# A change to a kernel

A Trainium2 kernel in raw Bass. Each change is traced through the code before it is run; then its result is given, and at the end why.

## The inputs

From the reference program:

~~~python
D_MODEL = 1024
BATCH = 1
SEQ = 1024
DEPTH = 1
DEC_BATCH = 1
DEC_SEQ = 64
PAST_LEN = 512
CHUNK = 64
CONV_W = 4
D_RNN = 1024
RG_BLOCKS = 8
RG_BW = D_RNN // RG_BLOCKS
RG_C = 8.0
D_ML = 2 * D_MODEL
H_ML = 8
DH_IN = D_ML // H_ML
DK = 128
DV = 256
D_FF = 4 * D_MODEL
EPS = 1e-6
IN_SIZES = (D_RNN, D_RNN, D_ML, D_ML, H_ML, H_ML, D_MODEL, D_MODEL)
D_IN_TOTAL = 2 * D_RNN + 2 * D_ML + 2 * H_ML + 2 * D_MODEL
kernel_name = 'hawk_mlstm_parallel_streaming_step'
~~~

The reference program's inputs, by name, type and shape:

~~~text
x_prompt: float32 [1, 1024, 1024]
x_sample: float32 [1, 64, 1024]
state_rglru_conv: float32 [1, 1, 3, 1024]
state_rglru_h: float32 [1, 1, 1024]
state_mlstm_conv: float32 [1, 1, 3, 2048]
state_mlstm_C: float32 [1, 1, 8, 256, 128]
state_mlstm_n: float32 [1, 1, 8, 128]
state_mlstm_m: float32 [1, 1, 8]
norm_mix: float32 [1, 1024]
w_in: float32 [1, 1024, 8208]
b_if: float32 [1, 16]
conv_rglru_w: float32 [1, 4, 1024]
conv_rglru_b: float32 [1, 1024]
rglru_wa: float32 [1, 8, 128, 128]
rglru_ba: float32 [1, 1024]
rglru_wx: float32 [1, 8, 128, 128]
rglru_bx: float32 [1, 1024]
rglru_lambda: float32 [1, 1024]
conv_mlstm_w: float32 [1, 4, 2048]
conv_mlstm_b: float32 [1, 2048]
mlstm_wq: float32 [1, 8, 256, 128]
mlstm_wk: float32 [1, 8, 256, 128]
mlstm_wv: float32 [1, 8, 256, 256]
w_branch_a: float32 [1, 1024, 1024]
w_branch_b: float32 [1, 2048, 1024]
w_out: float32 [1, 1024, 1024]
norm_mlp: float32 [1, 1024]
w_mlp_up: float32 [1, 1024, 4096]
w_mlp_down: float32 [1, 4096, 1024]
norm_final: float32 [1024]
~~~

## The kernel

This version passes the check below. Parts that the changes do not touch are left out, as marked.

~~~python
from contextlib import ExitStack
import numpy as np
import concourse.bass as bass
from concourse import mybir
F32 = mybir.dt.float32
F32R = mybir.dt.float32r
ACT = mybir.ActivationFunctionType
ALU = mybir.AluOpType
P = 128
D_MODEL = 1024
SEQ = 1024
DEC_SEQ = 64
CONV_W = 4
TAIL = CONV_W - 1
HEADS = 8
# ... lines 16 to 22 left out
KB = D_MODEL // P
# ... lines 24 to 26 left out
COLS = SAMPLE0 + DEC_SEQ
TILES = 3
TW = COLS // TILES
BANK = 512
CH = 128
NCH = SEQ // CH + 1
KEY0 = [CH * c for c in range(NCH - 1)] + [COLS - CH]
COL0 = [CH * c for c in range(NCH - 1)] + [SAMPLE0]
VW = DV + 1
CLEN = [CH] * (NCH - 1) + [DEC_SEQ]
CHUNK = 512
W_RG = 0
W_GATES = W_RG + 5 * KB
W_AO = W_GATES + 2
W_X0 = W_AO + 4 * KB
W_HEAD = W_X0 + 4
PER_HEAD = 14
W_GB = W_HEAD + PER_HEAD * HEADS - 4
# ... lines 45 to 48 left out
A_RG, B_RG = 1, 1
A_G = A_RG + 2 * KB
B_G = B_RG + 2 * KB
A_AO, B_AO = A_G + 1, B_G
A_X0, B_X0 = A_AO + KB, B_AO + KB
A_HD, B_HD = A_X0 + 1, B_X0 + 1
A_GB, B_GB = A_HD + 8 * HEADS - 1, B_HD + 8 * HEADS - 1
# ... lines 56 to 59 left out
S_ID = 0
# ... lines 61 to 63 left out
S_ML = S_RG + 8 * 13
S_GAIN = S_ML + 16 * 8
S_N0 = S_GAIN + 24
S_BIF = S_N0 + 8
S_M0 = S_BIF + 1
# ... lines 69 to 75 stand in the diff
def build(nc, x_t, small_d, rowmask_d, w_d, c0_d, rows_d, mixa_d, y_d, conv_d, hlast_d, c_d, n_d, m_d):
    outer = ExitStack()
    sb_in = lambda st, name, shape, dt=F32: st.enter_context(nc.sbuf_tensor(name, shape, dt))
    sb = lambda name, shape, dt=F32: sb_in(outer, name, shape, dt)
    sem = lambda name: outer.enter_context(nc.semaphore(name))
    ps = outer.enter_context(nc.psum_tensor("ps", [P, 8, BANK], F32))
    slot_a, slot_b = ps[:, 0:3, 0:TW], ps[:, 3:6, 0:TW]
    slots = [slot_a, slot_b]
    u_hi = sb("u_hi", [P, KB, COLS], F32R)
    u_lo = sb("u_lo", [P, KB, COLS], F32R)
    acc = sb("acc", [P, KB, COLS])
    w_raw = sb("w_raw", [P, 2, CHUNK])
    w_hi = sb("w_hi", [P, 2, CHUNK], F32R)
    w_lo = sb("w_lo", [P, 2, CHUNK], F32R)
    small = sb("small", [P, S_COLS])
# ... lines 91 to 103 stand in the diff
    mso = sb("mso", [HEADS, 2])
    with ExitStack() as st:
        p0 = sb_in(st, "p0", [P, 4, COLS])
    with ExitStack() as st:
        ya_hi = sb_in(st, "ya_hi", [P, KB, COLS], F32R)
        ya_lo = sb_in(st, "ya_lo", [P, KB, COLS], F32R)
# ... lines 110 to 130 stand in the diff
        tmp = sb_in(st, "tmp", [P, 4, COLS])
    kz = bc[:, 2, :]
    vt3 = vt[:].rearrange("p (c v) -> p c v", v=VW)
    conv1, conv2 = vt[:, 0:COLS], vt[:, COLS:2 * COLS]
    s_small, s_rowmask, s_raw0, s_raw1 = sem("small_in"), sem("rowmask_in"), sem("raw0_in"), sem("raw1_in")
    s_raw = [s_raw0, s_raw1]
    s_x = [sem(f"x_in{j}") for j in range(KB)]
    s_whi, s_wlo = sem("chunk_hi"), sem("chunk_split")
# ... lines 139 to 172 stand in the diff
    h_acc = sem("mixer_added")
    h_r, h_hi, h_s, h_lo = sem("hid_relu"), sem("hid_hi"), sem("hid_sq"), sem("hid_lo")
    f_sq, f_ssum, f_y = sem("final_squared"), sem("final_ssum"), sem("final_y")
    block = outer.enter_context(nc.Block())
    def as3(ap):
        return ap.rearrange("p (a b) -> p a b", a=TILES)
    def blk(t, n):
# ... lines 180 to 185 stand in the diff
        return small[:, bass.ds(n + S_GAIN + KB, 1)]
    def a_up(g, half):
        return (A_ML if isinstance(g, int) and g == 0 else A_ML + 1, B_ML)[half] + 8 * g
    def loop(eng, n, body):
        with eng.Fori(0, n) as i:
            body(i)
    @block.sync
    def _(sp):
        sp.dma_start(small[:], small_d).then_inc(s_small, 16)
# ... lines 195 to 198 left out
        def more(i):
            for c in range(2):
                src = w_d[bass.ds(sp.snap(2 * i + 2 + c), 1)].rearrange("a p m -> p (a m)")
                sp.wait_ge(s_wlo, 2 * i + c + 1)
                sp.dma_start(w_raw[:, c, :], src).then_inc(s_raw[c], 16)
# ... lines 204 to 211 left out
        sp.wait_ge(w_dve, ROWS_DVE)
# ... lines 213 to 219 left out
    def _(pool):
# ... lines 221 to 224 left out
        def split(c, j, first):
# ... lines 226 to 230 left out
            nc.gpsimd.tensor_tensor(w_lo[:, c, :], w_raw[:, c, :], w_hi[:, c, :].bitcast(F32),
                                    ALU.subtract).then_inc(s_wlo, 1)
# ... lines 233 to 239 left out
    def _(pe):
        def product(slot, blocks, rhs_hi, rhs_lo, before=None, done=None):
            last_k = len(blocks) - 1
            for k, (chunk, ws, off, last) in enumerate(blocks):
                if chunk is not None:
                    pe.wait_ge(s_wlo, chunk + 1)
                if before is not None:
                    before(k)
                hi, lo = w_hi[:, ws, off:off + P], w_lo[:, ws, off:off + P]
                for n, (w, r) in enumerate(((hi, rhs_hi), (hi, rhs_lo), (lo, rhs_hi))):
                    for t in range(TILES):
                        mm = nc.tensor.matmul(slots[slot][:, t, :], w, r(k)[:, t * TW:(t + 1) * TW],
                                              start=(k == 0 and n == 0), stop=(k == last_k and n == 2))
                if last:
                    mm.then_inc(s_chunk, 1)
                elif k == last_k and done is not None:
                    mm.then_inc(done, 1)
# ... lines 257 to 259 left out
            return [(c, 1 - ws, off, last) for c, ws, off, last in full(chunk)]
        U = (lambda k: u_hi[:, k, :], lambda k: u_lo[:, k, :])
        def norm_sum(src, wait):
            wait()
# ... lines 264 to 289 stand in the diff
            pe.wait_ge(s_drB, B_AO + n)
            product(1, full(W_AO + 4 * n), *U)
            pe.wait_ge(s_drA, A_AO + n)
            product(0, full(W_AO + 4 * n + 2), lambda k: ya_hi[:, k, :], lambda k: ya_lo[:, k, :],
                    before=lambda k: pe.wait_ge(r_ylo, k + 1 + FREE))
        loop(pe, KB, ao)
        pe.wait_ge(w_dve, ROWS_DVE)
        pe.wait_ge(w_act, ROWS_ACT)
        for r, row in enumerate((EE, MASK)):
            for c in range(NCH):
                o = (r * NCH + c) * HEADS
                mm = nc.tensor.transpose(ps[:, 6, o:o + HEADS], acc[0:HEADS, row, KEY0[c]:KEY0[c] + CH],
                                         small[0:HEADS, S_ID:S_ID + HEADS])
        mm.then_inc(w_tr, 1)
        def xm(chunk, a, b):
            pe.wait_ge(s_drA, a)
            product(0, full(chunk), *U)
            pe.wait_ge(s_drB, b)
            product(1, full(chunk + 2), *U)
        xm(W_X0, A_X0, B_X0)
        pe.wait_ge(w_colz, 1)
        def head(h, last):
            c0, a0, b0 = W_HEAD + PER_HEAD * h, A_HD + 8 * h, B_HD + 8 * h
            C = (lambda k: xc_hi[:, k, :], lambda k: xc_lo[:, k, :])
            pe.wait_ge(s_drA, a0)
            product(0, [(c0, 0, 0, False), (None, 0, P, False)], *C,
                    before=lambda k: pe.wait_ge(m_clo, 2 * h + k + 1), done=s_k_mm)
            pe.wait_ge(s_drB, b0)
            product(1, [(None, 0, 2 * P, False), (None, 0, 3 * P, True)], *C)
            pe.wait_ge(s_wlo, c0 + 2)
            pe.wait_ge(s_drA, a0 + 1)
            for c in range(NCH):
# ... lines 322 to 325 left out
                for cb in range(2):
                    wv_hi, wv_lo = (w[:, 1, cb * DV:(cb + 1) * DV] for w in (w_hi, w_lo))
                    x_hi, x_lo = (x[:, cb, k0:k0 + CH] for x in (xm_hi, xm_lo))
                    for n, (l, r) in enumerate(((x_hi, wv_hi), (x_hi, wv_lo), (x_lo, wv_hi))):
                        mm = nc.tensor.matmul(out, l, r, start=(cb == 0 and n == 0), stop=(cb == 1 and n == 2))
# ... lines 331 to 345 left out
            for c in range(NCH):
# ... lines 347 to 362 left out
                state = None if c == 0 else csm if c == NCH - 1 else cst[:, c % 2, :]
# ... lines 364 to 386 left out
            for m in range(KB):
                ws, off = (m // 2) % 2, (m % 2) * 2 * P
                first = c1 + m // 2 if m % 2 == 0 else None
                pe.wait_ge(s_dr[m % 2], (b1 if m % 2 else a1) + m // 2)
                product(m % 2, [(first, ws, off, False), (None, ws, off + P, m % 2 == 1)], *Y,
                        before=lambda k: pe.wait_ge(m_ylo, 2 * h + k + 1), done=s_bb)
# ... lines 393 to 405 left out
        def up(g, a):
            def pair(i):
                for half in range(2):
                    pe.wait_ge(s_dr[half], (a, B_ML)[half] + 8 * g + i)
                    product(half, full(W_MLP + 32 * g + 4 * i + 2 * half), *U,
                            before=lambda k: pe.wait_ge(s_nlo, KB + k + 1))
            loop(pe, KB // 2, pair)
        def down(g):
            def pair(i):
                for half in range(2):
                    pe.wait_ge(s_dr[half], (A_ML + 1, B_ML)[half] + 8 * g + 4 + i)
                    product(half, full(W_MLP + 32 * g + 16 + 4 * i + 2 * half), *A,
                            before=lambda k: pe.wait_ge(h_lo, 8 * g + k + 1 + FREE))
            loop(pe, KB // 2, pair)
        def n2():
            pe.wait_ge(s_drA, A_N2)
# ... lines 422 to 430 left out
        def n3():
            pe.wait_ge(s_drA, A_N3)
            pe.wait_ge(f_ssum, KB)
        norm_sum(tmp[:, 1, :], n3)
    @block.scalar
# ... lines 436 to 472 stand in the diff
            act.wait_ge(s_chunk, W_RG + 5 * n + 5)
            nc.scalar.activation(as3(acc[:, I, :]), slot_b, ACT.Sigmoid, bias=rp[:, 6:7]).then_inc(s_drB, 1)
        def y_hi(n):
            act.wait_ge(r_y, n + 1)
            a(blk(ya_hi, n), acc[:, GG, :], ACT.Copy, r_yhi)
        def rg(n, last):
            act.wait_ge(s_drB, B_RG + 2 * n + 1)
            a(acc[:, SQ, :], acc[:, G, :], ACT.Square, r_sq)
            act.wait_ge(s_drA, A_RG + 2 * n + 2)
            a(acc[:, TH, :], acc[:, R, :], ACT.Tanh, r_th, scale=rc8[:, 0:1])
            act.wait_ge(r_inner, n + 1)
            a(acc[:, SQ, :], acc[:, SQ, :], ACT.Tanh, r_tg, scale=GELU_C * GELU_K)
            act.wait_ge(r_th, n + 1)
            a(acc[:, R, :], acc[:, R, :], ACT.Exp, r_a, scale=rc8[:, 0:1])
            if not last:
                act.wait_ge(r_ix, n + 1)
                convolve(n + 1)
            act.wait_ge(r_p, n + 1)
            a(acc[:, TH, :], acc[:, TH, :], ACT.Sqrt, r_gain, scale=-1.0)
# ... lines 492 to 526 stand in the diff
        a(row(EM), row(MM), ACT.Exp, w_act, scale=-1.0)
        act.wait_ge(w_dve, 14)
        a(row(LF), row(LF), ACT.Exp, w_act)
        act.wait_ge(w_dve, ROWS_DVE)
        a(row(MASK), row(MASK), ACT.Exp, w_act)
        act.wait_ge(w_act, ROWS_ACT)
        for n, r in enumerate((AR, LF, EM)):
# ... lines 534 to 545 stand in the diff
                act.wait_ge(m_conv, TAIL * (2 * h + cb) + TAIL)
                a(conv2, conv1, ACT.Sigmoid, m_sig)
                act.wait_ge(m_silu, 2 * h + cb + 1)
                a(xc_hi[:, cb, :], conv1, ACT.Copy, m_chi)
        def load_head(h):
            one = bass.ds(h, 1)
# ... lines 552 to 572 stand in the diff
            act.wait_ge(s_va, h + 1)
            act.wait_ge(m_clo, 2 * h + 2)
            half_v = lambda lo, n: flat[:, lo * BANK:lo * BANK + n * DV].rearrange("p (c v) -> p c v", v=DV)
            nc.scalar.activation(vt3[:, 0:6, 0:DV], half_v(0, 6), ACT.Copy).then_inc(s_drA, 1)
            act.wait_ge(s_chunk, c0 + 2)
            nc.scalar.activation(vt3[:, 6:NCH, 0:DV], half_v(3, NCH - 6), ACT.Copy).then_inc(s_drB, 1)
# ... lines 579 to 589 left out
                a(bc[:, 0:3, t0:t0 + n], o, ACT.Copy, m_oe)
                if c + 2 < NCH:
                    keys(c + 2)
            act.wait_ge(m_c, NCH * (h + 1))
# ... lines 594 to 604 stand in the diff
            if not last:
# ... lines 606 to 612 stand in the diff
        act.wait_ge(s_drA, A_GB)
        act.wait_ge(m_cout, 32 * HEADS + 16)
        def load(dram, n, dst, inc):
            act.dma_start(dst, dram[bass.ds(n, 1)].rearrange("a p c -> p (a c)")).then_inc(inc, 16)
        for half in range(2):
            load(mixa_d, half, tmp[:, 2 + half, :], g_in[half])
# ... lines 619 to 626 stand in the diff
                    load(mixa_d, n + 2, tmp[:, 2 + half, :], g_in[half])
        loop(act, KB // 2 - 1, lambda i: gb(i, False))
        gb(KB // 2 - 1, True)
        act.wait_ge(g_lo, KB)
        for half in range(2):
            load(x_t, half, tmp[:, half, :], o_in[half])
        def wo(i, last):
            for half in range(2):
                n = 2 * i + half
                act.wait_ge(s_dr[half], (A_WO, B_WO)[half] + i + 1)
# ... lines 637 to 642 left out
        def up(g):
            def pair(i):
                for half in range(2):
                    j = 8 * g + 2 * i + half
                    act.wait_ge(s_chunk, W_MLP + 32 * g + 4 * i + 2 * half + 2)
                    act.wait_ge(h_s, j - 1 + 2 * FREE)
                    nc.scalar.activation(as3(tmp[:, half, :]), slots[half], ACT.Relu).then_inc(s_dr[half], 1)
                    act.wait_ge(s_dr[half], a_up(g, half) + i + 1)
# ... lines 651 to 653 left out
        act.wait_ge(s_norm, 2)
        nc.scalar.activation(as3(tmp[:, 3, :]), slot_a, ACT.Identity, scale=1.0 / D_MODEL, bias=eps_c[:, 0:1])\
            .then_inc(s_drA, 1)
# ... lines 657 to 666 left out
    def _(dve):
        V = nc.vector
        def stt(out, in0, scalar, in1, op0, op1, inc):
            V.scalar_tensor_tensor(out, in0, scalar, in1, op0, op1).then_inc(inc, 1)
        def tt(out, in0, in1, op, inc):
            V.tensor_tensor(out, in0, in1, op).then_inc(inc, 1)
        dve.sem_inc(r_ylo, FREE)
        dve.sem_inc(h_s, 2 * FREE)
        dve.sem_inc(h_lo, FREE)
        dve.sem_inc(h_acc, FREE)
        V.memset(rpre[:, 0:TAIL], 0.0).then_inc(s_const_dve, 1)
# ... lines 678 to 690 left out
        ] + [
            lambda: V.scalar_tensor_tensor(c[3], c[7], 1.0, c[5], ALU.add, ALU.mult),
            lambda: V.tensor_tensor(c[4], c[1], lam, ALU.subtract),
            lambda: V.tensor_scalar(c[4], c[4], -RG_C / 2, None, ALU.mult),
# ... lines 695 to 729 stand in the diff
            V.tensor_copy(o[:, TAIL:], pre[:, COLS:COLS + TAIL]).then_inc(inc, 1)
# ... lines 731 to 736 stand in the diff
            tails(rpre, n, r_cs)
            for k in range(1, CONV_W):
                dve.wait_ge(r_tap0, n + 1)
# ... lines 740 to 745 stand in the diff
            tt(rx_lo[:], acc[:, XC, :], rx_hi[:].bitcast(F32), ALU.subtract, r_xlo)
        def inner(n):
            dve.wait_ge(r_sq, n + 1)
            stt(acc[:, SQ, :], acc[:, SQ, :], 1.0 / GELU_C, acc[:, G, :], ALU.add, ALU.mult, r_inner)
        def ix(n):
            dve.wait_ge(s_drB, B_RG + 2 * n + 2)
            tt(acc[:, I, :], acc[:, I, :], acc[:, XC, :], ALU.mult, r_ix)
        def rg(n, last):
            inner(n)
            dve.wait_ge(r_tg, n + 1)
            dve.wait_ge(r_ylo, n + FREE)
            stt(acc[:, GG, :], acc[:, SQ, :], 1.0, acc[:, G, :], ALU.add, ALU.mult, r_gg)
            dve.wait_ge(r_a, n + 1)
            tt(acc[:, H, :], acc[:, R, :], acc[:, R, :], ALU.mult, r_a2)
            dve.wait_ge(r_a2, n + 1)
            stt(acc[:, TH, :], acc[:, H, :], 1.0, acc[:, TH, :], ALU.add, ALU.mult, r_p)
            if not last:
                convolve(n + 1)
            dve.wait_ge(r_gain, n + 1)
            dve.wait_ge(r_ix, n + 1)
            tt(acc[:, I, :], acc[:, I, :], acc[:, TH, :], ALU.mult, r_b)
            dve.wait_ge(r_b, n + 1)
            V.memset(acc[:, R, CARRY:CARRY + 1], 0.0).then_inc(r_fix, 1)
            V.tensor_copy(acc[:, I, CARRY:CARRY + 1], h0(n)).then_inc(r_fix, 1)
            if not last:
                x_lo(n + 1)
# ... lines 772 to 777 stand in the diff
            V.tensor_copy(o[:, 1:2], acc[:, H, COLS - 1:COLS]).then_inc(r_hs, 1)
            dve.wait_ge(r_gg, n + 1)
            stt(acc[:, GG, :], acc[:, GG, :], 0.5, acc[:, H, :], ALU.mult, ALU.mult, r_y)
            if not last:
                ix(n + 1)
            dve.wait_ge(r_y, n + 1)
            dve.wait_ge(r_yhi, n + 1)
# ... lines 785 to 790 stand in the diff
        rg(KB - 1, True)
        row = lambda j, s=slice(0, COLS): acc[0:HEADS, j, s]
        pr, gap, sa = slice(0, SEQ), slice(SEQ, SAMPLE0), slice(SAMPLE0, COLS)
        chunks = lambda ap: ap.rearrange("p (c t) -> p c t", t=CH)
# ... lines 795 to 797 left out
        row_steps = [
# ... lines 799 to 813 left out
            lambda: V.tensor_tensor(chunks(row(MASK, pr)), chunks(row(EE, pr)), ends(AR, 0, SEQ // CH), ALU.add),
            lambda: V.memset(row(MASK, gap), 0.0),
            lambda: V.tensor_scalar(row(MASK, sa), row(EE, sa), row(AR, slice(COLS - 1, COLS)), None, ALU.add),
# ... lines 817 to 835 stand in the diff
        some_rows(0, 7)
        ao(0)
        some_rows(7, ROWS_DVE)
        with dve.Fori(1, KB) as n:
            ao(n)
        dve.wait_ge(w_tr, 1)
        V.tensor_copy(ecol[:].rearrange("p r c h -> p (r c h)"), ps[:, 6, 0:2 * NCH * HEADS]).then_inc(w_col, 1)
        dve.wait_ge(w_col, 1)
        V.memset(ecol[0:CH - DEC_SEQ, 1, NCH - 1, :], 0.0).then_inc(w_colz, 1)
        dve.wait_ge(w_st, 48)
# ... lines 846 to 863 stand in the diff
                    if k > 1:
                        dve.wait_ge(m_conv, TAIL * (2 * h + cb) + k - 1)
                    stt(conv1, preq[:, k:k + COLS], bp[:, cb, k:k + 1], conv1, ALU.mult, ALU.add, m_conv)
                    if k == 2:
                        other(1)
                other(2)
                dve.wait_ge(m_sig, 2 * h + cb + 1)
                tt(conv1, conv1, conv2, ALU.mult, m_silu)
                other(3)
# ... lines 873 to 879 stand in the diff
                          ecol[:, :, :, bass.ds(h, 1)].rearrange("p r c a -> p (r c a)")).then_inc(m_hcol, 1)
# ... lines 881 to 887 stand in the diff
            for c in range(NCH):
                t, n = slice(COL0[c], COL0[c] + CLEN[c]), CLEN[c]
                mask = small[:, S_MASK:S_MASK + n] if c < NCH - 1 else small[:, S_MASK8:S_MASK8 + n]
                stt(bc[:, 0, t], bc[:, 0, t], hcol[:, 0, c:c + 1], mask, ALU.add, ALU.add, m_mask)
            dve.wait_ge(s_drB, b0 + 1)
            dve.wait_ge(m_dec, 2 * h + 2)
            tt(bc[:, 1, :], bc[:, 1, :], preq[:, 0:COLS], ALU.mult, m_qw)
            def weigh(c):
                t0, n = COL0[c], CLEN[c]
                dve.wait_ge(m_s_mm, NCH * h + c + 1)
                dve.wait_ge(m_e, 2 * h + 2)
# ... lines 899 to 903 left out
            for c in range(NCH):
# ... lines 905 to 907 left out
                if c == 0:
                    dve.wait_ge(m_cout, 32 * h + 16)
                    V.tensor_copy(cst[:, 1, :], new).then_inc(m_c, 1)
                elif c < NCH - 1:
                    dve.wait_ge(m_c, NCH * h + c)
# ... lines 913 to 917 left out
                if c + 1 < NCH:
                    t1, n1 = COL0[c + 1], CLEN[c + 1]
                    state = csm if c + 2 == NCH else cst[:, (c + 1) % 2, :]
                    dve.wait_ge(m_c, NCH * h + c + 1)
                    dve.wait_ge(m_cs, h + 1)
                    dve.wait_ge(m_qw, h + 1)
                    dve.wait_ge(m_sw, NCH * h + c + 2)
# ... lines 925 to 929 left out
                    weigh(c + 2)
            o = nso[:, bass.ds(h, 1), :].rearrange("p a s -> p (a s)")
            dve.wait_ge(m_c, NCH * (h + 1))
# ... lines 933 to 950 stand in the diff
                dve.wait_ge(m_yhi, 2 * h + cb + 1)
                tt(yb_lo[:, cb, :], bc[:, cb, :], yb_hi[:, cb, :].bitcast(F32), ALU.subtract, m_ylo)
            cy = c0 + (6 if last else 10)
            def add(m):
                if m % 2 == 0:
                    dve.wait_ge(s_bb, 4 * h + m // 2 + 1)
                else:
                    dve.wait_ge(s_chunk, cy + m // 2 + 1)
                tt(as3(acc[:, m, :]), slots[m % 2], as3(acc[:, m, :]), ALU.add, s_dr[m % 2])
# ... lines 960 to 966 stand in the diff
        head(HEADS - 1, True)
        dve.wait_ge(s_drA, A_GB)
        dve.wait_ge(s_drB, B_GB)
# ... lines 970 to 976 stand in the diff
                tt(tmp[:, half, :], tmp[:, half, :], tmp[:, 2 + half, :], ALU.add, g_mix)
                dve.wait_ge(g_mix, n + 1)
                dve.wait_ge(g_hi, n + 1)
                tt(blk(act_lo, n), tmp[:, half, :], blk(act_hi, n).bitcast(F32), ALU.subtract, g_lo)
        loop(dve, KB // 2, gb)
        V.memset(tmp[:, 3, :], 0.0).then_inc(s_zero, 1)
        dve.wait_ge(s_zero, 2)
        def wo(i):
            for half in range(2):
                n = 2 * i + half
                dve.wait_ge(s_chunk, W_OUT + 2 * n + 2)
                dve.wait_ge(o_in[half], 16 * i + 16)
                tt(as3(blk(acc, n)), slots[half], as3(tmp[:, half, :]), ALU.add, s_dr[half])
                dve.wait_ge(s_dr[half], (A_WO, B_WO)[half] + i + 1)
                dve.wait_ge(s_nhi, KB + n + 1)
# ... lines 992 to 996 left out
        def up(g):
            def pair(i):
                dve.wait_ge(h_acc, KB * g + FREE)
                for half in range(2):
                    j = 8 * g + 2 * i + half
                    dve.wait_ge(s_dr[half], a_up(g, half) + i + 1)
# ... lines 1003 to 1009 left out
        def down(g, last=False):
# ... lines 1011 to 1043 left out
def kernel(**inputs):
# ... lines 1045 to 1048 left out
    cols = np.zeros((D_MODEL, COLS), f32)
# ... lines 1050 to 1058 left out
    xr, gr, xm, zm = (tiles(w_in[:, at[i]:at[i + 1]]) for i in range(4))
# ... lines 1060 to 1091 left out
    small = np.zeros((P, S_COLS), f32)
# ... lines 1093 to 1097 left out
    rg = np.zeros((KB, P, 13), f32)
# ... lines 1099 to 1134 left out
    for s in range(2):
        conv = r["out_conv"][:, :, TAIL * s:TAIL * s + TAIL].transpose(2, 1, 0)
# ... lines 1137 to 1145 left out
~~~

## The check

Each version is built for the chip and then run in the instruction-level simulator with its race detector on. The run must end, and the outputs must be finite and agree with the reference within bounds. A version can fail by a data race, a semaphore race, a deadlock, NaN or inf, wrong values, a read of memory that it has not written, or a refusal by the build. The simulator fills memory that was never written with NaN and refuses most reads of bytes that still belong to an earlier tile.

## Change 1, to the kernel above

~~~diff
--- before.py
+++ after.py
@@ -69,7 +69,7 @@
 S_COLS = S_M0 + 1
 XC, R, I, TH, G, SQ, H, GG = range(8)
 IG, LF, EM, FF, MASK, MM, AR, EE = range(8)
-ROWS_DVE, ROWS_ACT = 18, 6
+ROWS_DVE, ROWS_ACT = 18, 7
 FREE = 1
 GELU_C = 0.044715
 GELU_K = 0.7978845608028654
@@ -91,13 +91,7 @@
     ones = sb("ones", [P, P])
     eps_c = sb("eps_c", [P, 1])
     warm = sb("warm", [P, 1])
-    c8 = sb("c8", [P, 8, KB])
-    rp = sb("rp", [P, 13])
-    rc8 = sb("rc8", [P, 1])
-    bp = sb("bp", [P, 2, 8])
-    ecol = sb("ecol", [P, 2, NCH, HEADS])
-    hcol = sb("hcol", [P, 2, NCH])
-    dec = sb("dec", [P, NCH])
+    rstd = sb("rstd", [P, COLS])
     cso = sb("cso", [P, 24, 6])
     hso = sb("hso", [P, KB, 2])
     nso = sb("nso", [P, HEADS, 2])
@@ -110,21 +104,31 @@
         rpre = sb_in(st, "rpre", [P, COLS + TAIL])
         rx_hi = sb_in(st, "rx_hi", [P, COLS], F32R)
         rx_lo = sb_in(st, "rx_lo", [P, COLS], F32R)
+        c8 = sb_in(st, "c8", [P, 8, KB])
+        rp = sb_in(st, "rp", [P, 13])
+        rc8 = sb_in(st, "rc8", [P, 1])
+        rcol = sb_in(st, "rcol", [P, NCH])
     with ExitStack() as st:
         yb_hi = sb_in(st, "yb_hi", [P, 2, COLS], F32R)
         yb_lo = sb_in(st, "yb_lo", [P, 2, COLS], F32R)
         xm_hi = sb_in(st, "xm_hi", [P, 2, COLS], F32R)
         xm_lo = sb_in(st, "xm_lo", [P, 2, COLS], F32R)
-        xc_hi = sb_in(st, "xc_hi", [P, 2, COLS], F32R)
-        xc_lo = sb_in(st, "xc_lo", [P, 2, COLS], F32R)
         preq = sb_in(st, "preq", [P, COLS + TAIL])
         vt = sb_in(st, "vt", [P, NCH * VW])
-        bc = sb_in(st, "bc", [P, 4, COLS])
+        bc = sb_in(st, "bc", [P, 3, COLS])
         cst = sb_in(st, "cst", [P, 2, VW])
         csm = sb_in(st, "csm", [P, VW])
         kt = sb_in(st, "kt", [P, 2, P])
         sw = sb_in(st, "sw", [P, 2, P])
         zw = sb_in(st, "zw", [P, 2, P])
+        bp = sb_in(st, "bp", [P, 2, 8])
+        ecol = sb_in(st, "ecol", [P, 2, NCH, HEADS])
+        hcol = sb_in(st, "hcol", [P, 2, NCH])
+        dec = sb_in(st, "dec", [P, NCH])
+        with ExitStack() as st2:
+            xc_hi = sb_in(st2, "xc_hi", [P, 2, COLS], F32R)
+            xc_lo = sb_in(st2, "xc_lo", [P, 2, COLS], F32R)
+        em = sb_in(st, "em", [P, 1, COLS])
     with ExitStack() as st:
         act_hi = sb_in(st, "act_hi", [P, KB, COLS], F32R)
         act_lo = sb_in(st, "act_lo", [P, KB, COLS], F32R)
@@ -139,34 +143,35 @@
     s_chunk = sem("chunk_multiplied")
     s_drA, s_drB = sem("slot_a_drained"), sem("slot_b_drained")
     s_dr = [s_drA, s_drB]
-    s_half = sem("half_chunk_multiplied")
     s_va, s_k_mm, s_r_mm, s_bb = sem("v_first_mm"), sem("k_mm"), sem("r_mm"), sem("branch_b_even_mm")
     s_out = sem("stored")
     s_const, s_const_dve = sem("constants_set"), sem("pads_zeroed")
     r_cs, r_hs, m_cs2, m_dec = sem("rg_tails"), sem("rg_h_out"), sem("ml_tails"), sem("ml_decays")
-    s_sq, s_ssum, s_norm, s_std, s_rstd, s_nrm, s_nhi, s_nlo = [sem(n) for n in (
-        "squared", "squares_summed", "norm_mm", "std", "rstd", "normed", "normed_hi", "normed_lo")]
+    s_sq, s_ssum, s_norm, s_std, s_rstd, s_nhi, s_nlo = [sem(n) for n in (
+        "squared", "squares_summed", "norm_mm", "std", "rstd", "normed_hi", "normed_lo")]
+    n_diag, n_bc, n_out = sem("rstd_diagonals"), sem("rstd_broadcast_mm"), sem("rstd_out")
     s_sp, s_spv = sem("softplus_act"), sem("softplus_dve")
     (r_pre, r_tap0, r_g, r_xhi, r_sq, r_th, r_tg, r_a, r_gain, r_yhi) = [sem("rg_" + n) for n in (
         "pre", "tap0", "g", "x_hi", "sq", "th", "tg", "a", "gain", "y_hi")]
     (r_rp, r_pad, r_conv, r_xlo, r_inner, r_ix, r_a2, r_p, r_b, r_fix, r_scan, r_gg, r_y, r_ylo) = [
         sem("rg_" + n) for n in ("params", "pads", "conv", "x_lo", "inner", "ix", "a2", "p", "b", "carry",
                                  "scan", "gg", "y", "y_lo")]
-    w_act, w_dve, w_tr, w_col, w_colz, w_st = [sem("rows_" + n) for n in (
-        "act", "dve", "transposed", "cols", "cols_zeroed", "stored")]
-    ao_st = sem("mix_a_stored")
-    (m_pre, m_xhi, m_tap0, m_sig, m_chi, m_v, m_e, m_kt, m_zs, m_yhi) = [sem("ml_" + n) for n in (
-        "pre", "x_hi", "tap0", "sig", "c_hi", "v", "e", "kt", "zs", "y_hi")]
-    (m_bp, m_pad, m_conv, m_silu, m_clo, m_hcol, m_mask, m_qw, m_sw, m_c, m_rec, m_hn, m_y, m_ylo,
+    w_pre, w_act, w_dve, w_tr, w_col, w_colz, w_st = [sem("rows_" + n) for n in (
+        "pre", "act", "dve", "transposed", "cols", "cols_zeroed", "stored")]
+    ao_sig, ao_st = sem("ga_sigmoid"), sem("mix_a_stored")
+    (m_xhi, m_tap0, m_sig, m_chi, m_v, m_e, m_kt, m_zs, m_yhi) = [sem("ml_" + n) for n in (
+        "x_hi", "tap0", "sig", "c_hi", "v", "e", "kt", "zs", "y_hi")]
+    (m_bp, m_pad, m_xlo, m_conv, m_silu, m_clo, m_hcol, m_mask, m_qw, m_sw, m_c, m_rec, m_hn, m_y, m_ylo,
      m_cs, m_no) = [sem("ml_" + n) for n in (
-         "params", "pads", "conv", "silu", "c_lo", "head_cols", "masked", "qw", "scores_w", "state", "rec",
+         "params", "pads", "x_lo", "conv", "silu", "c_lo", "head_cols", "masked", "qw", "scores_w", "state", "rec",
          "h", "y", "y_lo", "sample_n", "n_out")]
     m_s_mm, m_u_mm, m_o_mm = sem("scores_mm"), sem("state_mm"), sem("h_mm")
     m_one, m_z, m_oe = sem("ml_v_ones"), sem("ml_z"), sem("ml_o_out")
+    m_em = sem("ml_exp_m_in")
     m_bc, m_c0, m_cout = sem("rows_in"), sem("sample_state_in"), sem("states_stored")
     s_zero = sem("branch_b_zeroed")
     s_warm = sem("table_loaded")
-    g_t, g_mix, g_hi, g_lo = [sem("merge_" + n) for n in ("t", "mix", "hi", "lo")]
+    g_sig, g_t, g_mix, g_hi, g_lo = [sem("merge_" + n) for n in ("sig", "t", "mix", "hi", "lo")]
     g_in = [sem(f"mix_a_in{j}") for j in range(2)]
     o_in = [sem(f"x_again_in{j}") for j in range(2)]
     o_sq, o_ssum = sem("res_squared"), sem("res_ssum")
@@ -180,6 +185,8 @@
         if isinstance(n, int):
             return t[:, n, :]
         return t[:, bass.ds(n, 1), :].rearrange("p a c -> p (a c)")
+    def gain(n):
+        return small[:, S_GAIN + n:S_GAIN + n + 1]
     def gain2(n):
         if isinstance(n, int):
             return small[:, S_GAIN + KB + n:S_GAIN + KB + n + 1]
@@ -264,26 +271,41 @@
             for t in range(TILES):
                 mm = nc.tensor.matmul(slot_a[:, t, :], ones[:], src[:, t * TW:(t + 1) * TW], start=True, stop=True)
             mm.then_inc(s_norm, 1)
-        def n1():
+        def first_norm():
             pe.wait_ge(s_const, 2)
             pe.wait_ge(s_ssum, KB)
-        norm_sum(p0[:, 2, :], n1)
-        def rg(i):
+            for c in range(NCH):
+                mm = nc.tensor.matmul(ps[:, 6, c:c + 1], p0[:, 2, KEY0[c]:KEY0[c] + CH], ones[:, 0:1],
+                                      start=True, stop=True)
+            mm.then_inc(s_norm, 1)
+        def broadcast(t):
+            pe.wait_ge(n_diag, 2)
+            if t == 2:
+                pe.wait_ge(n_out, 1)
+            nc.tensor.matmul(ps[:, 6 + t % 2, 0:TW], ones[:], p0[:, 3, t * TW:(t + 1) * TW],
+                             start=True, stop=True).then_inc(n_bc, 1)
+        def rg(i, first=False):
             for half in range(2):
+                start = first and half == 0
                 c = W_RG + 10 * i + 5 * half
                 pick = full_odd if half else full
                 a0, b0 = A_RG + 4 * i + 2 * half, B_RG + 4 * i + 2 * half
                 pe.wait_ge(s_drA, a0)
-                product(0, pick(c), *U, before=lambda k: pe.wait_ge(s_nlo, k + 1))
+                product(0, pick(c), *U, before=(lambda k: pe.wait_ge(s_nlo, k + 1)) if start else None)
                 pe.wait_ge(s_drB, b0)
-                product(1, pick(c + 2), *U)
+                if start:
+                    first_norm()
+                product(1, pick(c + 2), *U, before=(lambda k: broadcast(k - 4) if 4 <= k < 7 else None)
+                        if start else None)
                 x = (lambda k: rx_hi[:], lambda k: rx_lo[:])
                 pe.wait_ge(s_drA, a0 + 1)
                 pe.wait_ge(r_xlo, 2 * i + half + 1)
                 product(0, [(c + 4, half, 0, False)], *x, done=s_r_mm)
                 pe.wait_ge(s_drB, b0 + 1)
                 product(1, [(None, half, P, True)], *x)
-        loop(pe, KB // 2, rg)
+        rg(0, True)
+        with pe.Fori(1, KB // 2) as i:
+            rg(i)
         pe.wait_ge(s_drA, A_G)
         product(0, full(W_GATES), *U)
         def ao(n):
@@ -436,37 +458,35 @@
     def _(act):
         def a(out, in_, f, inc, **kw):
             nc.scalar.activation(out, in_, f, **kw).then_inc(inc, 1)
+        act.sem_inc(s_drA, 1)
         act.sem_inc(s_drB, 1)
         act.sem_inc(ao_st, 16)
         act.sem_inc(m_cout, 16)
         act.wait_ge(s_const, 2)
         act.wait_ge(s_small, 16)
+        act.wait_ge(s_spv, 1)
+        a(c8[:, 2, :], c8[:, 1, :], ACT.Exp, s_sp, scale=-1.0)
         for j in range(KB):
             act.wait_ge(s_x[j], 16)
+            a(u_hi[:, j, :], acc[:, j, :], ACT.Copy, s_nhi, scale=gain(j))
             if j >= 2:
                 act.wait_ge(s_ssum, j - 1)
             a(p0[:, j % 2, :], acc[:, j, :], ACT.Square, s_sq)
-        act.wait_ge(s_spv, 1)
-        a(c8[:, 2, :], c8[:, 1, :], ACT.Exp, s_sp, scale=-1.0)
         def std(n, dst):
             act.wait_ge(s_norm, n + 1)
             nc.scalar.activation(as3(dst), slot_a, ACT.Sqrt, scale=1.0 / D_MODEL, bias=eps_c[:, 0:1])\
                 .then_inc(s_drA, 1)
-        std(0, p0[:, 3, :])
-        for j in range(KB):
-            act.wait_ge(s_nrm, j + 1)
-            a(u_hi[:, j, :], acc[:, j, :], ACT.Copy, s_nhi)
+        act.wait_ge(s_norm, 1)
+        a(rcol[:], ps[:, 6, 0:NCH], ACT.Sqrt, s_std, scale=1.0 / D_MODEL, bias=eps_c[:, 0:1])
+        for t in range(TILES):
+            act.wait_ge(n_bc, t + 1)
+            a(rstd[:, t * TW:(t + 1) * TW], ps[:, 6 + t % 2, 0:TW], ACT.Copy, n_out)
         def convolve(n):
-            act.wait_ge(s_chunk, W_RG + 5 * n + 2)
-            nc.scalar.activation(as3(rpre[:, TAIL:]), slot_a, ACT.Copy).then_inc(s_drA, 1)
             act.wait_ge(r_pad, n + 1)
             a(acc[:, XC, :], rpre[:, 0:COLS], ACT.Identity, r_tap0, scale=rp[:, 0:1], bias=rp[:, 4:5])
         def x_hi(n):
             act.wait_ge(r_conv, TAIL * n + TAIL)
             a(rx_hi[:], acc[:, XC, :], ACT.Copy, r_xhi)
-        def gr_out(n):
-            act.wait_ge(s_chunk, W_RG + 5 * n + 4)
-            nc.scalar.activation(as3(acc[:, G, :]), slot_b, ACT.Copy).then_inc(s_drB, 1)
         def gates_out(n):
             act.wait_ge(s_r_mm, n + 1)
             nc.scalar.activation(as3(acc[:, R, :]), slot_a, ACT.Sigmoid, bias=rp[:, 5:6]).then_inc(s_drA, 1)
@@ -492,35 +512,30 @@
             if not last:
                 x_hi(n + 1)
                 nc.scalar.activation(warm[:], eps_c[:], ACT.Sigmoid).then_inc(s_warm, 1)
-                act.wait_ge(r_gg, n + 1)
-                gr_out(n + 1)
                 act.wait_ge(r_scan, n + 1)
                 gates_out(n + 1)
             y_hi(n)
         convolve(0)
         x_hi(0)
-        gr_out(0)
         gates_out(0)
         loop(act, KB - 1, lambda n: rg(n, False))
         rg(KB - 1, True)
         act.wait_ge(r_ylo, KB + FREE)
         act.dma_start(acc[0:HEADS, MASK, :], rowmask_d).then_inc(s_rowmask, 16)
-        act.wait_ge(s_chunk, W_GATES + 2)
         row = lambda j: acc[0:HEADS, j, :]
-        nc.scalar.activation(as3(row(IG)), slot_a[0:HEADS], ACT.Identity,
-                             bias=small[0:HEADS, S_BIF:S_BIF + 1]).then_inc(w_act, 1)
-        nc.scalar.activation(as3(row(LF)), slot_a[32:32 + HEADS], ACT.Identity,
-                             bias=small[32:32 + HEADS, S_BIF:S_BIF + 1]).then_inc(s_drA, 1)
+        act.wait_ge(w_pre, 1)
+        a(row(IG), row(IG), ACT.Identity, w_act, bias=small[0:HEADS, S_BIF:S_BIF + 1])
+        act.wait_ge(s_drA, A_AO)
+        a(row(LF), acc[32:32 + HEADS, LF, :], ACT.Identity, w_act, bias=small[32:32 + HEADS, S_BIF:S_BIF + 1])
         def ao(n):
-            act.wait_ge(s_chunk, W_AO + 4 * n + 2)
-            act.wait_ge(ao_st, 16 * n + 16)
-            nc.scalar.activation(as3(rpre[:, 0:COLS]), slot_b, ACT.Sigmoid).then_inc(s_drB, 1)
+            act.wait_ge(s_drB, B_AO + n + 1)
+            a(rpre[:, 0:COLS], rpre[:, 0:COLS], ACT.Sigmoid, ao_sig)
             dst = mixa_d[bass.ds(n, 1)].rearrange("a p c -> p (a c)")
             act.wait_ge(s_drA, A_AO + n + 1)
             act.dma_start(dst, rpre[:, 0:COLS]).then_inc(ao_st, 16)
         act.wait_ge(w_dve, 1)
         a(row(EM), row(EM), ACT.Exp, w_act, scale=-1.0)
-        act.wait_ge(w_act, 2)
+        act.wait_ge(w_act, 3)
         a(row(EM), row(EM), ACT.Ln, w_act, bias=ones[0:HEADS, 0:1])
         ao(0)
         act.wait_ge(w_dve, 7)
@@ -534,12 +549,10 @@
             act.dma_start(rows_d[:, n, :], row(r)).then_inc(w_st, 16)
         with act.Fori(1, KB) as n:
             ao(n)
-        def xm(h, chunk):
+        def xm(h):
             for cb in range(2):
-                act.wait_ge(s_chunk, chunk + 2 * cb + 2)
-                a(as3(preq[:, TAIL:]), slots[cb], ACT.Copy, m_pre)
-                a(as3(xm_hi[:, cb, :]), slots[cb], ACT.Copy, m_xhi)
                 act.wait_ge(m_pad, 4 * h + 2 * cb + 2)
+                a(xm_hi[:, cb, :], preq[:, TAIL:], ACT.Copy, m_xhi)
                 if cb:
                     act.wait_ge(m_clo, 2 * h + 1)
                 a(conv1, preq[:, 0:COLS], ACT.Identity, m_tap0, scale=bp[:, cb, 0:1], bias=bp[:, cb, 4:5])
@@ -552,21 +565,22 @@
             src = rows_d[one].rearrange("a r c -> a (r c)")
             act.dma_start(bc[:, 0:2, :].rearrange("p r c -> p (r c)"),
                           src[:, 0:2 * COLS].broadcast_to([P, 2 * COLS])).then_inc(m_bc, 16)
-            act.dma_start(bc[:, 3, :], src[:, 2 * COLS:].broadcast_to([P, COLS])).then_inc(m_bc, 16)
             act.dma_start(csm[:, 0:DV], c0_d[one].rearrange("a p v -> p (a v)")).then_inc(m_c0, 16)
         act.wait_ge(s_chunk, W_X0 + 2)
         act.wait_ge(w_st, 48)
         act.wait_ge(ao_st, 16 * KB + 16)
         load_head(0)
-        xm(0, W_X0)
+        xm(0)
         flat = ps[:].rearrange("p a b -> p (a b)")
         def head(h, last):
             c0 = W_HEAD + PER_HEAD * h
+            em_row = rows_d[bass.ds(h, 1)].rearrange("a r c -> a (r c)")[:, 2 * COLS:]
             act.wait_ge(s_k_mm, h + 1)
             nc.scalar.activation(as3(kz), slot_a, ACT.Copy).then_inc(s_drA, 1)
             act.wait_ge(s_chunk, c0 + 1)
             nc.scalar.activation(as3(preq[:, 0:COLS]), slot_b, ACT.Copy, scale=float(DK) ** -0.5)\
                 .then_inc(s_drB, 1)
+            act.dma_start(em[:, 0, :], em_row.broadcast_to([P, COLS])).then_inc(m_em, 16)
             act.wait_ge(m_mask, NCH * (h + 1))
             for s in (slice(0, SEQ), slice(SAMPLE0, COLS)):
                 a(bc[:, 0, s], bc[:, 0, s], ACT.Exp, m_e)
@@ -594,11 +608,10 @@
             for s in range(2):
                 act.dma_start(c_d[bass.ds(h + HEADS * s, 1)].rearrange("a p v -> p (a v)"), cst[:, s, 0:DV])\
                    .then_inc(m_cout, 16)
-            act.wait_ge(s_chunk, c0 + 4)
-            act.wait_ge(m_rec, 3 * h + 2)
-            nc.scalar.activation(as3(kz), slot_a, ACT.Sigmoid).then_inc(s_drA, 1)
-            act.wait_ge(s_chunk, c0 + 6)
-            nc.scalar.activation(as3(preq[:, 0:COLS]), slot_b, ACT.Sigmoid).then_inc(s_drB, 1)
+            act.wait_ge(s_drA, A_HD + 8 * h + 3)
+            a(kz, kz, ACT.Sigmoid, m_zs)
+            act.wait_ge(s_drB, B_HD + 8 * h + 3)
+            a(preq[:, 0:COLS], preq[:, 0:COLS], ACT.Sigmoid, m_zs)
             for cb in range(2):
                 act.wait_ge(m_y, 2 * h + cb + 1)
                 a(yb_hi[:, cb, :], bc[:, cb, :], ACT.Copy, m_yhi)
@@ -606,7 +619,7 @@
                 act.wait_ge(m_ylo, 2 * h + 2)
                 act.wait_ge(m_o_mm, NCH * (h + 1))
                 load_head(h + 1)
-                xm(h + 1, c0 + 6)
+                xm(h + 1)
         loop(act, HEADS - 1, lambda h: head(h, False))
         head(HEADS - 1, True)
         act.wait_ge(s_drB, B_GB)
@@ -619,8 +632,8 @@
         def gb(i, last):
             for half in range(2):
                 n = 2 * i + half
-                act.wait_ge(s_chunk, W_GB + 2 * n + 2)
-                nc.scalar.activation(as3(tmp[:, half, :]), slots[half], ACT.Sigmoid).then_inc(s_dr[half], 1)
+                act.wait_ge(s_dr[half], (A_GB, B_GB)[half] + i + 1)
+                a(tmp[:, half, :], tmp[:, half, :], ACT.Sigmoid, g_sig)
                 act.wait_ge(g_mix, n + 1)
                 a(blk(act_hi, n), tmp[:, half, :], ACT.Copy, g_hi)
                 if not last:
@@ -695,35 +708,34 @@
             lambda: V.scalar_tensor_tensor(c[0], c[3], -2 * RG_C, c[4], ALU.mult, ALU.add),
         ]
         steps[0]().then_inc(s_spv, 1)
+        def rest(slot, dst, inc):
+            tt(as3(dst), slot, as3(rstd[:]), ALU.mult, inc)
         for j in range(KB):
+            dve.wait_ge(s_nhi, j + 1)
+            stt(u_lo[:, j, :], acc[:, j, :], gain(j), u_hi[:, j, :].bitcast(F32), ALU.mult, ALU.subtract, s_nlo)
             dve.wait_ge(s_sq, j + 1)
             if j == 0:
                 V.tensor_copy(p0[:, 2, :], p0[:, 0, :]).then_inc(s_ssum, 1)
             else:
                 dve.wait_ge(s_ssum, j)
                 tt(p0[:, 2, :], p0[:, 2, :], p0[:, j % 2, :], ALU.add, s_ssum)
+        dve.wait_ge(s_std, 1)
+        V.reciprocal(rcol[:], rcol[:]).then_inc(s_rstd, 1)
+        dve.wait_ge(s_rstd, 1)
+        ident = small[:, S_ID:S_ID + P]
+        full_w, rest_w = NCH - 1, COLS - SEQ
+        tt(p0[:, 3, 0:SEQ].rearrange("p (c t) -> p c t", t=CH),
+           ident.rearrange("p (a t) -> p a t", a=1).broadcast_to([P, full_w, CH]),
+           rcol[:, 0:full_w].rearrange("p (c a) -> p c a", a=1).broadcast_to([P, full_w, CH]), ALU.mult, n_diag)
+        V.tensor_scalar(p0[:, 3, SEQ:], ident[:, CH - rest_w:], rcol[:, NCH - 1:NCH], None, ALU.mult)\
+            .then_inc(n_diag, 1)
         dve.wait_ge(s_sp, 1)
         for k, step in enumerate(steps[1:]):
             dve.wait_ge(s_spv, k + 1)
             step().then_inc(s_spv, 1)
-        def norm(n, scale, src, dst, drained):
-            dve.wait_ge(s_drA, drained)
-            V.reciprocal(scale, scale).then_inc(s_rstd, 1)
-            dve.wait_ge(s_rstd, n + 1)
-            for j in range(KB + 1):
-                if j < KB:
-                    g = S_GAIN + KB * n + j
-                    if j >= 2:
-                        dve.wait_ge(s_nlo, KB * n + j - 1)
-                    stt(dst(j), src(j), small[:, g:g + 1], scale, ALU.mult, ALU.mult, s_nrm)
-                if j >= 1:
-                    dve.wait_ge(s_nrm, KB * n + j)
-                    dve.wait_ge(s_nhi, KB * n + j)
-                    tt(u_lo[:, j - 1, :], dst(j - 1), u_hi[:, j - 1, :].bitcast(F32), ALU.subtract, s_nlo)
-        x_blk = lambda j: acc[:, j, :]
-        norm(0, p0[:, 3, :], x_blk, x_blk, A_RG)
         dve.wait_ge(s_spv, len(steps))
         dve.wait_ge(s_const_dve, 1)
+        dve.wait_ge(n_out, TILES)
         def tails(pre, n, inc):
             o = cso[:, bass.ds(n, 1), :].rearrange("p a s -> p (a s)")
             V.tensor_copy(o[:, 0:TAIL], pre[:, SEQ:SEQ + TAIL]).then_inc(inc, 1)
@@ -731,6 +743,8 @@
         def convolve(n):
             V.tensor_copy(rp[:], small[:, bass.ds(13 * n + S_RG, 13)]).then_inc(r_rp, 1)
             V.tensor_copy(rc8[:], c8[:, 0, bass.ds(n, 1)]).then_inc(r_rp, 1)
+            dve.wait_ge(s_chunk, W_RG + 5 * n + 2)
+            rest(slot_a, rpre[:, TAIL:], s_drA)
             dve.wait_ge(r_rp, 2 * n + 2)
             dve.wait_ge(s_drA, A_RG + 2 * n + 1)
             V.tensor_copy(rpre[:, SAMPLE0:SAMPLE0 + TAIL], rp[:, 8:8 + TAIL]).then_inc(r_pad, 1)
@@ -740,6 +754,9 @@
                 if k > 1:
                     dve.wait_ge(r_conv, TAIL * n + k - 1)
                 stt(acc[:, XC, :], rpre[:, k:k + COLS], rp[:, k:k + 1], acc[:, XC, :], ALU.mult, ALU.add, r_conv)
+        def gr_out(n):
+            dve.wait_ge(s_chunk, W_RG + 5 * n + 4)
+            rest(slot_b, acc[:, G, :], s_drB)
         def x_lo(n):
             dve.wait_ge(r_xhi, n + 1)
             dve.wait_ge(r_conv, TAIL * n + TAIL)
@@ -772,6 +789,8 @@
             dve.wait_ge(r_fix, 2 * n + 2)
             V.tensor_tensor_scan(acc[:, H, :], acc[:, R, :], acc[:, I, :], 0.0, ALU.mult, ALU.add)\
                 .then_inc(r_scan, 1)
+            if not last:
+                gr_out(n + 1)
             dve.wait_ge(r_scan, n + 1)
             o = hso[:, bass.ds(n, 1), :].rearrange("p a s -> p (a s)")
             V.tensor_copy(o[:, 0:1], acc[:, H, SEQ - 1:SEQ]).then_inc(r_hs, 1)
@@ -785,6 +804,7 @@
             tt(blk(ya_lo, n), acc[:, GG, :], blk(ya_hi, n).bitcast(F32), ALU.subtract, r_ylo)
         h0 = lambda n: small[:, bass.ds(13 * n + S_RG + 11, 1)]
         convolve(0)
+        gr_out(0)
         x_lo(0)
         ix(0)
         loop(dve, KB - 1, lambda n: rg(n, False))
@@ -817,19 +837,25 @@
             lambda: V.memset(row(AR, gap), 0.0),
         ]
         assert len(row_steps) == ROWS_DVE
-        dve.wait_ge(w_act, 1)
-        dve.wait_ge(s_drA, A_AO)
+        dve.wait_ge(s_chunk, W_GATES + 2)
+        dve.wait_ge(r_yhi, KB)
+        tt(as3(row(IG)), slot_a[0:HEADS], as3(rstd[0:HEADS]), ALU.mult, w_pre)
+        tt(as3(acc[32:32 + HEADS, LF, :]), slot_a[32:32 + HEADS], as3(rstd[32:32 + HEADS]), ALU.mult, s_drA)
+        dve.wait_ge(w_act, 2)
         def some_rows(first, end):
             for k in range(first, end):
                 if k:
                     dve.wait_ge(w_dve, k)
                 if k == 1:
-                    dve.wait_ge(w_act, 3)
+                    dve.wait_ge(w_act, 4)
                 if k == 2:
                     dve.wait_ge(s_rowmask, 16)
                 row_steps[k]().then_inc(w_dve, 1)
         def ao(n):
-            dve.wait_ge(s_drB, B_AO + n + 1)
+            dve.wait_ge(s_chunk, W_AO + 4 * n + 2)
+            dve.wait_ge(ao_st, 16 * n + 16)
+            rest(slot_b, rpre[:, 0:COLS], s_drB)
+            dve.wait_ge(ao_sig, n + 1)
             dve.wait_ge(s_chunk, W_AO + 4 * n + 4)
             o = as3(rpre[:, 0:COLS])
             tt(o, slot_a, o, ALU.mult, s_drA)
@@ -846,18 +872,20 @@
         V.memset(acc[:], 0.0).then_inc(s_zero, 1)
         dve.wait_ge(w_colz, 1)
         dve.wait_ge(s_zero, 1)
-        def xm(h, between=lambda step: None):
+        def xm(h, chunk, drained, between=lambda step: None):
             V.tensor_copy(bp[:].rearrange("p a b -> p (a b)"), small[:, bass.ds(16 * h + S_ML, 16)])\
                 .then_inc(m_bp, 1)
             dve.wait_ge(m_bp, h + 1)
             for cb in range(2):
                 other = between if cb else (lambda step: None)
-                dve.wait_ge(m_pre, 2 * h + cb + 1)
+                dve.wait_ge(s_chunk, chunk + 2 * cb + 2)
+                rest(slots[cb], preq[:, TAIL:], s_dr[cb])
+                dve.wait_ge(s_dr[cb], drained[cb])
                 V.tensor_copy(preq[:, SAMPLE0:SAMPLE0 + TAIL], bp[:, cb, 5:5 + TAIL]).then_inc(m_pad, 1)
                 V.memset(preq[:, 0:TAIL], 0.0).then_inc(m_pad, 1)
                 tails(preq, 2 * h + cb + KB, m_cs2)
                 dve.wait_ge(m_xhi, 2 * h + cb + 1)
-                tt(as3(xm_lo[:, cb, :]), slots[cb], as3(xm_hi[:, cb, :].bitcast(F32)), ALU.subtract, s_dr[cb])
+                tt(xm_lo[:, cb, :], preq[:, TAIL:], xm_hi[:, cb, :].bitcast(F32), ALU.subtract, m_xlo)
                 other(0)
                 for k in range(1, CONV_W):
                     dve.wait_ge(m_tap0, 2 * h + cb + 1)
@@ -873,7 +901,7 @@
                 dve.wait_ge(m_chi, 2 * h + cb + 1)
                 dve.wait_ge(m_silu, 2 * h + cb + 1)
                 tt(xc_lo[:, cb, :], conv1, xc_hi[:, cb, :].bitcast(F32), ALU.subtract, m_clo)
-        xm(0)
+        xm(0, W_X0, (A_HD, B_HD))
         def head(h, last):
             c0, a0, b0 = W_HEAD + PER_HEAD * h, A_HD + 8 * h, B_HD + 8 * h
             V.tensor_copy(hcol[:].rearrange("p r c -> p (r c)"),
@@ -881,7 +909,7 @@
             V.tensor_copy(csm[:, DV:], small[:, bass.ds(h + S_N0, 1)]).then_inc(m_cs, 1)
             dve.wait_ge(m_clo, 2 * h + 2)
             V.memset(vt3[:, :, DV:], 1.0).then_inc(m_one, 1)
-            dve.wait_ge(m_bc, 32 * h + 32)
+            dve.wait_ge(m_bc, 16 * h + 16)
             V.tensor_copy(dec[:, 0:NCH - 1], bc[:, 1, CH - 1:SEQ:CH]).then_inc(m_dec, 1)
             V.tensor_copy(dec[:, NCH - 1:], bc[:, 1, COLS - 1:COLS]).then_inc(m_dec, 1)
             dve.wait_ge(m_hcol, h + 1)
@@ -933,18 +961,23 @@
             for s in range(2):
                 V.tensor_copy(o[:, s:s + 1], cst[:, s, DV:DV + 1]).then_inc(m_no, 1)
             dve.wait_ge(m_oe, NCH * (h + 1))
-            r = bc[:, 3, :]
+            dve.wait_ge(m_em, 16 * h + 16)
+            r = em[:, 0, :]
             stt(r, kz, -1.0, r, ALU.mult, ALU.max, m_rec)
             dve.wait_ge(m_rec, 3 * h + 1)
             tt(r, kz, r, ALU.max, m_rec)
             dve.wait_ge(m_rec, 3 * h + 2)
             V.reciprocal(r, r).then_inc(m_rec, 1)
             dve.wait_ge(m_rec, 3 * h + 3)
-            tt(bc[:, 0:2, :], bc[:, 0:2, :], bc[:, 3:4, :].broadcast_to([P, 2, COLS]), ALU.mult, m_hn)
+            tt(bc[:, 0:2, :], bc[:, 0:2, :], em[:].broadcast_to([P, 2, COLS]), ALU.mult, m_hn)
             dve.wait_ge(m_hn, h + 1)
-            dve.wait_ge(s_drA, a0 + 3)
+            dve.wait_ge(s_chunk, c0 + 4)
+            rest(slot_a, kz, s_drA)
+            dve.wait_ge(s_chunk, c0 + 6)
+            rest(slot_b, preq[:, 0:COLS], s_drB)
+            dve.wait_ge(m_zs, 2 * h + 1)
             tt(bc[:, 0, :], bc[:, 0, :], kz, ALU.mult, m_y)
-            dve.wait_ge(s_drB, b0 + 3)
+            dve.wait_ge(m_zs, 2 * h + 2)
             tt(bc[:, 1, :], bc[:, 1, :], preq[:, 0:COLS], ALU.mult, m_y)
             for cb in range(2):
                 dve.wait_ge(m_y, 2 * h + cb + 1)
@@ -960,7 +993,7 @@
             done = 0
             if not last:
                 done = 4
-                xm(h + 1, add)
+                xm(h + 1, c0 + 6, (a0 + 4, b0 + 4), add)
             for m in range(done, KB):
                 add(m)
         loop(dve, HEADS - 1, lambda h: head(h, False))
@@ -970,7 +1003,9 @@
         def gb(i):
             for half in range(2):
                 n = 2 * i + half
-                dve.wait_ge(s_dr[half], (A_GB, B_GB)[half] + i + 1)
+                dve.wait_ge(s_chunk, W_GB + 2 * n + 2)
+                rest(slots[half], tmp[:, half, :], s_dr[half])
+                dve.wait_ge(g_sig, n + 1)
                 tt(tmp[:, half, :], tmp[:, half, :], blk(acc, n), ALU.mult, g_t)
                 dve.wait_ge(g_t, n + 1)
                 dve.wait_ge(g_in[half], 16 * i + 16)
~~~

### Trace

1. Hunks in order.
   - `ROWS_ACT` 6→7.
   - `rstd` [P,COLS] is global. `c8/rp/rc8/rcol` move to the second stack; `bp/ecol/hcol/dec` move to the third. `bc` shrinks from 4 rows to 3, and `em` is laid over `xc_hi`.
   - Semaphores: `s_half`, `s_nrm`, `m_pre` go; `n_diag`, `n_bc`, `n_out`, `w_pre`, `ao_sig`, `m_xlo`, `m_em`, `g_sig` come.
   - PE: the first norm moves into banks 6 and 7 inside `rg(0, True)`.
   - ACT: `u_hi` is now x·gain, and drains leave this engine. DVE: `rest` multiplies slots by `rstd` on drain.
   - Row gates, `ao`, `xm`, head gates and `gb` follow that pattern.

2. Shapes. The identity window in `p0[:, 3, SEQ:]` has to meet `KEY0`. COLS is a multiple of 3 with a gap of at least 3 after SEQ; taking SAMPLE0=1028 gives COLS=1092, TW=364, NCH=9, KEY0[8]=964, `rest_w`=68. `rcol[p,8]` belongs to token 964+p. Column 1024+j takes `ident[:, 60+j]`, so p=60+j and the token is 1024+j. Columns 0..1023 take `ident[p,t]*rcol[p,c]`. A ones matmul then gives 1/std of each column on every partition. Gap columns give 1/sqrt(eps), which is finite. The indices agree.

3. Space, since the growth lands near the limit.
   - Outer: u_hi, u_lo, acc 104832; weights 12288; small about 2344; ones 512; eps and warm 8; rstd 4368; cso, hso, nso, mso 712. Sum 125064.
   - Stacks: second 83352, third 86056, last 69888+17472=87360.
   - Total 212424 of about 212,800 (about 208 KiB); roughly a hundred bytes of padding still fits. The offsets of `small` lie partly in left-out lines.

4. Does the new start deadlock? `act.sem_inc(s_drA, 1)` replaces the increment of `std(0)`, so `A_RG`=1 is met. PE runs product 0 on `s_nlo` 1..8, then `first_norm` waits `s_ssum` 8. Neither needs `rstd`. `s_norm`=1 releases ACT's Sqrt into `rcol`, `s_std` releases the reciprocal, and `n_diag`=2 releases `broadcast(0)` at k=4. t=1 goes to bank 7. t=2 returns to bank 6 after `n_out` 1. ACT copies in order and DVE waits `n_out` 3. No cycle.

5. PSUM. Bank 6 is read by ACT for `rcol`; broadcast 0 overwrites it only after `n_diag`, which follows `s_std`. Bank 7 is written while bank 6 is read, so there is no collision. The nine one-column matmuls each set `start`; the Trainium skill's PSUM page says this clears the bank's bits and not its data, and none of them accumulates. Slot B's own accumulation is in banks 3..5, untouched.

6. `rg` trips. DVE `convolve(n)` drains slot A to 2n+2; `gates_out(n)` adds the next. Trip n=0 gives 2 and 3; n=3 gives 8 and 9; n=7 gives 16 and 17=`A_G`. Slot B has the same counts.
   Does dropping ACT's `r_gg` wait leave `acc[SQ]` open? The next Square waits `s_drB` B_RG+2n+3, raised by `gr_out(n+1)`, which DVE issues after the `r_gg` instruction; VectorE is strict FIFO by the skill's TensorE page. `acc[G]` is overwritten by DVE itself: its own `r_a2` wait, on an instruction after the `r_gg` one, closes its reads, with `r_sq` for ACT's read. `gr_out(n+1)` needs chunk 5n+9, whose product waits for the earlier gates and the split weights, so DVE is not stuck behind `x_lo`.

7. Rows. DVE writes IG (`w_pre`) and LF on partitions 32..39 (`s_drA`=`A_AO`). ACT raises `w_act` 1, 2 for biases, 3 Exp, 4 Ln, 5 EM, 6 LF, 7 MASK. Waits for 2, 3, 4 and 7 agree. `some_rows(0,7)` needs `w_act` 4, which ACT reaches before its `ao(0)`. LF's ACT read starts at partition 32 and writes at 0, one input only.

8. `ao`: DVE waits `ao_st` 16n+16 (16, then 64 at n=3, 128 at n=7) before rewriting `rpre`. ACT's sigmoid follows `s_drB`, the product follows `ao_sig`, the store follows `s_drA`. `rpre` is never rewritten under its DMA.

9. Overlays. Does `ecol`, now over the end of `ya_lo`, cut off PE reads? It is written after DVE's `ao(7)`, which waits W_AO+32, and after `w_tr`, so those reads are done. `xc_hi` covers part of `rpre`; ACT waits `ao_st` 16·KB+16 first. `xc_lo` over `rp` and `c8` comes long after their last readers, which `s_dr` and `r_a` cover.

10. `em` over `xc_hi`. The DMA is issued after ACT's `s_chunk, c0 + 1`, the last q product, and `C` is read by no printed product after it. DVE waits `m_em` 16h+16: 16, 64 at h=3, 128 at h=7. The next `xc_hi` write waits `m_silu` of head h+1, which DVE issues after `m_hn`, so `em` has been read. `m_bc` is 16 per head, matching one DMA.

11. `xm`: drains use a0+4, b0+4; head 0 uses `A_HD`, `B_HD`. `preq` is refilled for cb=1 after `m_xhi` and `m_tap0` for cb=0. `m_xlo` has no printed waiter; PE's `m_clo` 2h+2 comes from a later DVE instruction in FIFO order, covering `xm_lo`.
    Now `xm_hi` takes gap columns holding convolution state, not zero. Does v leak? Those keys are in the last window, where `ecol[0:64,1,8]` is zeroed. The ones column in `vt3` would already have counted them in the normalizer, so the mask must exclude them. The values are finite.

12. Head gates: `rest` writes `kz` after `m_hn`, and `preq` after `m_oe`, when the q readers are done. Sigmoids wait a0+3 and b0+3; the products wait `m_zs` 2h+1, 2h+2. Whether a left-out line also raises `m_zs` cannot be seen.

13. `gb`: `tmp[half]` is refilled on DVE after its own `g_hi` wait of the previous pair. The first write follows chunk W_GB+2, past every PE read of the old stack. All eight input products are multiplied by `rstd` once; the k, q, v products take already scaled data. `Copy` with a per-partition scale is an ordinary pointer operand.

14. Weighing: no printed line gives a fault. The riskiest new access is the `em` DMA over `xc_hi`, closed by `act.wait_ge(s_chunk, c0 + 1)` before it and `m_silu` after. The small space margin and reused `m_zs` remain as residual risk. The forecast is a pass.

Verdict before the run: it passes the check (chance of passing: 80 in 100).

### Result

The version passed the check.

## Why change 1 passed

A near version failed with a data race:

~~~text
RaceCondition: Single-core race (core 0)
READ(preq) without proper synchronization with prior op WRITE(preq) which is DVE instruction #270, but this READ is only synchronized with DVE instructions through #269.
Prior Instruction I-4930 : DVE TensorCopy wait:S[slot_a_drained]>=27 out=[dt.float32@preq_set+1028:[[1095, 128], [1, 3]]] in=[dt.float32@bp_set+5:[[16, 128], [1, 3]]]  update:S[ml_pads]++1
Current Instruction I-4022 : ACT Activation wait:S[slot_a_drained]>=27 out=[dt.float32r@xm_hi_set:[[2184, 128], [1, 1092]]] in=[dt.float32@preq_set+3:[[1095, 128], [1, 1092]], 0, 1, 0] func=ActivationFunctionType.Copy  update:S[ml_x_hi]++1
~~~

From that version to this one:

~~~diff
--- before.py
+++ after.py
@@ -550,9 +550,8 @@
         with act.Fori(1, KB) as n:
             ao(n)
-        def xm(h, drained):
+        def xm(h):
             for cb in range(2):
-                act.wait_ge(s_dr[cb], drained[cb])
+                act.wait_ge(m_pad, 4 * h + 2 * cb + 2)
                 a(xm_hi[:, cb, :], preq[:, TAIL:], ACT.Copy, m_xhi)
-                act.wait_ge(m_pad, 4 * h + 2 * cb + 2)
                 if cb:
                     act.wait_ge(m_clo, 2 * h + 1)
@@ -572,5 +571,5 @@
         act.wait_ge(ao_st, 16 * KB + 16)
         load_head(0)
-        xm(0, (A_HD, B_HD))
+        xm(0)
         flat = ps[:].rearrange("p a b -> p (a b)")
         def head(h, last):
@@ -621,5 +620,5 @@
                 act.wait_ge(m_o_mm, NCH * (h + 1))
                 load_head(h + 1)
-                xm(h + 1, (A_HD + 8 * h + 4, B_HD + 8 * h + 4))
+                xm(h + 1)
         loop(act, HEADS - 1, lambda h: head(h, False))
         head(HEADS - 1, True)
~~~

The change moves the drain of `slots[cb]` to DVE, and `xm_hi` is now copied from `preq[:, TAIL:]`, elements 3 to 1094. DVE writes that range twice before the copy: `rest(slots[cb], preq[:, TAIL:], s_dr[cb])` fills it, then `tensor_copy` puts three state values at `SAMPLE0`, elements 1028 to 1030, inside the range read. This is where it could most easily break.

`act.wait_ge(m_pad, 4 * h + 2 * cb + 2)` keeps it right. It stands before the `xm_hi` copy and counts both pad writes: 2 for head 0, `cb` 0; 32 for head 7, `cb` 1.

The near version waited there on `s_dr[cb]` and took `m_pad` only after the copy. The message names the pair: DVE TensorCopy I-4930 writing `preq_set+1028`, three wide, and ACT I-4022 reading `preq_set+3`, 1092 wide. Both wait on `slot_a_drained`>=27, which equals `A_HD`, so one increment releases both and nothing orders them. The deciding rule comes from the code and the message: a drain's semaphore covers the drain, not later writes to its buffer.

On a chip. No chip run of this version is shown, and a pass in the simulator leaves that open.

The trace in hindsight. The pass was reached without testing the access that decides it. Step 11 notes that `xm_hi` "takes gap columns holding convolution state" but never quotes the `m_pad` wait that orders that write, and step 14 ranks the `em` DMA as riskiest instead.

Step 9 is false in "`xc_hi` covers part of `rpre`": from the stack's start, with padding left out, `rpre` is bytes 69888 to 74268 and `xc_hi` 68584 to 77320, so all of it is covered. The `ao_st` wait named there still closes it. Step 1 is loose in two places: `rcol` is new rather than moved, and only the drains of the input products leave ACT, since `gates_out` and the k, q and v drains stay there.

Steps 3 and 12 rested partly on left-out lines (`small`'s size, other users of `m_zs`); the pass settles both for the simulator.

To carry over. When a drain moves to another engine and a later reader takes its data from the drained buffer, check that the reader waits for the last write into that buffer, patches after the drain included, and not for the drain alone.
